# Block with SSD and convolution mixer, then a routed mixture of experts

A Trainium2 kernel in Tile, and a series of changes to it. Each change is traced through the code, then its result is given.

The kernel normalises and modulates 512 tokens, projects them through `w_in`, its `dt` columns aside, in three-term `float32r` products of high and low parts, and runs a chunked state-space branch beside a gated convolution branch. Large operands live in 8 KiB tiles of tag `u` in the `units` pool; `split` writes weight halves into three `whi` and three `wlo` slots, and the eight PSUM banks are shared out as `tr`, `pj`, `y` and `st`. After the output projection a router picks eight of 64 experts per token, and each expert gathers up to 128 rows of `h2_d` and scatters its weighted results to `y_d`. Experts with more than 128 tokens get extra blocks through `overflow`, nine static and the rest in a `For_i` loop. Dependencies tracked on tile and DRAM accesses, together with slot releases, order the engines and DMAs.

## The inputs

The reference program's inputs, by name, type and shape:

~~~text
x: float32 [1, 512, 1024]
c: float32 [1, 1024]
w_ada: float32 [1, 1024, 6144]
b_ada: float32 [1, 6144]
w_in: float32 [1, 1024, 11296]
ssd_conv_w: float32 [1, 4, 4096]
ssd_conv_b: float32 [1, 4096]
ssd_dt_bias: float32 [1, 32]
ssd_A_log: float32 [1, 32]
ssd_D: float32 [1, 32]
ssd_norm_w: float32 [1, 2048]
w_ssd_out: float32 [1, 2048, 1024]
sc_conv_w: float32 [1, 3, 1024]
w_sc_out: float32 [1, 1024, 1024]
w_o: float32 [1, 1024, 1024]
ln1_g: float32 [1, 1024]
ln1_b: float32 [1, 1024]
router_w: float32 [1, 1024, 64]
router_bias: float32 [1, 64]
w_gate: float32 [1, 64, 1024, 256]
w_up: float32 [1, 64, 1024, 256]
w_down: float32 [1, 64, 256, 1024]
sh_gate: float32 [1, 1024, 256]
sh_up: float32 [1, 1024, 256]
sh_down: float32 [1, 256, 1024]
ln2_g: float32 [1, 1024]
ln2_b: float32 [1, 1024]
~~~

## The kernel

This version passes the check below.

~~~python
from contextlib import ExitStack
import concourse.bass as bass
import concourse.tile as tile
from concourse import mybir
from concourse._compat import with_exitstack
F32 = mybir.dt.float32
FR = mybir.dt.float32r
BF = mybir.dt.bfloat16
I32 = mybir.dt.int32
AF = mybir.ActivationFunctionType
OP = mybir.AluOpType
AX = mybir.AxisListType
PSUM = bass.MemoryType.PSUM
DRAM = bass.MemoryType.DRAM
T, D, P = 512, 1024, 128
KD = D // P
NT = T // P
NH, G, NS, HP = 32, 8, 128, 4
E, FE = 64, 256
ALPHA = 2.0 ** 0.25
EPS = 1e-5
NUNIT = 14
NOVS = 9
C_Z, C_X, C_B, C_C, C_DT = 0, 2048, 4096, 5120, 6144
C_SB, C_SC, C_SH, C_GA, C_GB = 6176, 7200, 8224, 9248, 10272
NCOL = 11296
@with_exitstack
def block_kernel(ctx: ExitStack, tc: tile.TileContext, a, out, dbg=None):
    nc = tc.nc
    dbg = dbg or {}
    V, S, PE, GP, SY = nc.vector, nc.scalar, nc.tensor, nc.gpsimd, nc.sync
    def dump(name, ap):
        if name in dbg:
            SY.dma_start(dbg[name], ap)
    const = ctx.enter_context(tc.tile_pool(name="const", bufs=1))
    up = ctx.enter_context(tc.tile_pool(name="units", bufs=NUNIT))
    dram = ctx.enter_context(tc.tile_pool(name="dram", bufs=1, space=DRAM))
    ps = ctx.enter_context(tc.tile_pool(name="ps", bufs=1, space=PSUM))
    def bank(tag, bufs, dt=F32):
        return ps.tile([P, 512], dt, name="ps_" + tag, tag=tag, bufs=bufs)
    def unit(shape, dt=F32):
        t_ = up.tile([P, 2048], dt, name="u", tag="u")
        if len(shape) == 1:
            return t_
        return t_.rearrange("p (a b) -> p a b", a=shape[0])
    def rw(x):
        return x.bitcast(F32)
    jp = const.tile([P, P], F32, name="jp")
    GP.iota(jp, pattern=[[1, P]], base=0, channel_multiplier=-1, allow_small_or_imprecise_dtypes=True)
    ident = const.tile([P, P], F32, name="ident")
    V.tensor_scalar(ident, jp, 0.0, None, op0=OP.is_equal)
    tri = const.tile([P, P], F32, name="tri")
    V.tensor_scalar(tri, jp, 0.0, None, op0=OP.is_ge)
    ones = const.tile([P, P], F32, name="ones")
    V.memset(ones, 1.0)
    ones_g = const.tile([P, P], F32, name="ones_g")
    V.memset(ones_g, 1.0 / 256.0)
    epsc = const.tile([P, 1], F32, name="epsc")
    V.memset(epsc, EPS)
    def transpose(o, i, n=P):
        return PE.transpose(o, i, ident[:n, :n])
    def matmul3(o, lh, ll, rh, rl, start, stop):
        PE.matmul(o, lh, rh, start=start, stop=False)
        PE.matmul(o, lh, rl, start=False, stop=False)
        PE.matmul(o, ll, rh, start=False, stop=stop)
    def rows_bcast(ap, n, parts=P):
        return bass.AP(tensor=ap.tensor, offset=ap.offset, ap=[[0, parts], [1, n]])
    cv = const.tile([P, P], F32, name="cv")
    SY.dma_start(cv[:8, :], a["c"].rearrange("o (k p) -> (o k) p", p=P))
    cps = bank("tr", 2)
    transpose(cps[:, :8], cv[:8, :], 8)
    cs = const.tile([P, KD], F32, name="cs")
    S.activation(cs, cps[:, :8], AF.Silu)
    x_sb = {}
    ada_cm = tc.tile_pool(name="adap", bufs=2)
    ada_p = ada_cm.__enter__()
    early = tc.tile_pool(name="early", bufs=1)
    ep = early.__enter__()
    for t in range(NT):
        if t % 2 == 0:
            xu = unit([2, D])
        x_sb[t] = xu[:, t % 2]
        SY.dma_start(x_sb[t], a["x"][0, t * P:(t + 1) * P, :])
    mod_d = dram.tile([12, 512], F32, name="mod_d")
    def ada(j0, pool, nm):
        acc = bank("pj", 3)
        for k in range(KD):
            w = unit([2048])
            SY.dma_start(w, a["w_ada"][0, k * P:(k + 1) * P, j0 * 512:(j0 + 4) * 512])
            for j in range(4):
                PE.matmul(acc[32 * j:32 * j + 1, :], cs[:, k:k + 1], w[:, j * 512:(j + 1) * 512],
                          start=(k == 0), stop=(k == KD - 1), tile_position=(0, 32 * j))
        res = pool.tile([P, 512], F32, name=nm, tag=nm)
        bada = pool.tile([P, 512], F32, name=nm, tag=nm)
        V.memset(res, 0.0)
        for j in range(4):
            SY.dma_start(bada[32 * j:32 * j + 1, :], a["b_ada"][:, (j0 + j) * 512:(j0 + j + 1) * 512])
            V.tensor_tensor(res[32 * j:32 * j + 1, :], acc[32 * j:32 * j + 1, :],
                            bada[32 * j:32 * j + 1, :], op=OP.add)
        return res
    def ada_rows(j0):
        res = ada(j0, wkp, "wk")
        for j in range(4):
            SY.dma_start(mod_d[j0 + j:j0 + j + 1, :], res[32 * j:32 * j + 1, :])
    m0 = ada(0, ada_p, "ada")
    mcol_ps = bank("tr", 2)
    for q in range(4):
        transpose(mcol_ps[:, q * P:(q + 1) * P], m0[:, q * P:(q + 1) * P])
    mcol = mcol_ps.rearrange("p (q j i) -> p q j i", q=4, j=4)
    sh1 = const.tile([P, KD], F32, name="sh1")
    sc1 = const.tile([P, KD], F32, name="sc1")
    for j in range(2):
        V.tensor_copy(sh1[:, 4 * j:4 * j + 4], mcol[:, :, j, 0])
        V.tensor_scalar(sc1[:, 4 * j:4 * j + 4], mcol[:, :, 2 + j, 0], 1.0, None, op0=OP.add)
    def ln_stats(pool, src):
        st = pool.tile([P, 2, 6], F32, name="bst", bufs=2)
        for i in range(2):
            V.bn_stats(st[:, i, :], src[:, i * 512:(i + 1) * 512])
        mv = pool.tile([P, 2], F32, name="mv", bufs=2)
        V.bn_aggr(mv, st)
        rs = pool.tile([P, 1], F32, name="rs", bufs=2)
        S.activation(rs, mv[:, 1:2], AF.Sqrt, bias=epsc, scale=1.0)
        rstd = pool.tile([P, 1], F32, name="rstd", bufs=2)
        V.reciprocal(rstd, rs)
        return mv[:, 0:1], rstd
    hu = [(unit([4, T], FR), unit([4, T], FR)) for _ in range(2)]
    def hh(k):
        return hu[k // 4][0][:, k % 4, :]
    def hl(k):
        return hu[k // 4][1][:, k % 4, :]
    for t in range(NT):
        mu, rstd = ln_stats(ep, x_sb[t])
        V.tensor_scalar(x_sb[t], x_sb[t], mu, rstd, op0=OP.subtract, op1=OP.mult)
    wdt = ep.tile([P, KD, NH], F32, name="wdt")
    with nc.allow_non_contiguous_dma(reason="narrow columns"):
        SY.dma_start(wdt, a["w_in"][0, :, C_DT:C_DT + NH].rearrange("(k p) n -> p k n", p=P))
    dtp = bank("pj", 3)
    for k in range(KD):
        tp = bank("tr", 2)
        for t in range(NT):
            transpose(tp[:, t * P:(t + 1) * P], x_sb[t][:, k * P:(k + 1) * P])
        hr = ep.tile([P, T], F32, name="hr", bufs=4)
        V.tensor_scalar(hr, tp, sc1[:, k:k + 1], sh1[:, k:k + 1], op0=OP.mult, op1=OP.add)
        S.activation(hh(k), hr, AF.Copy)
        V.tensor_tensor(hl(k), hr, rw(hh(k)), op=OP.subtract)
        j = k % 4
        PE.matmul(dtp[32 * j:32 * j + 32, :], wdt[:, k, :], hr, start=(k < 4), stop=(k >= 4),
                  tile_position=(0, 32 * j))
    dtb = ep.tile([P, NH], F32, name="dtb")
    SY.dma_start(dtb, rows_bcast(a["ssd_dt_bias"], NH))
    alog = ep.tile([P, NH], F32, name="alog")
    SY.dma_start(alog, rows_bcast(a["ssd_A_log"], NH))
    aneg = ep.tile([P, NH], F32, name="aneg")
    S.activation(aneg, alog, AF.Exp)
    V.tensor_scalar(aneg, aneg, -1.0, None, op0=OP.mult)
    dts = ep.tile([P, T], F32, name="dts")
    S.activation(dts, dtp, AF.Copy)
    dtt = bank("tr", 2)
    for t in range(NT):
        transpose(dtt[:, t * P:(t + 1) * P], dts[:, t * P:(t + 1) * P])
    dt = const.tile([P, NT, NH], F32, name="dt")
    V.tensor_reduce(dt, dtt.rearrange("p (t j h) -> p t h j", t=NT, j=4), axis=AX.X, op=OP.add)
    V.tensor_tensor(dt, dt, dtb[:, None, :].to_broadcast([P, NT, NH]), op=OP.add)
    u = ep.tile([P, NT, NH], F32, name="sp_u")
    S.activation(u, dt, AF.Abs)
    S.activation(u, u, AF.Exp, scale=-1.0)
    w1 = ep.tile([P, NT, NH], F32, name="sp_w")
    V.tensor_scalar(w1, u, 1.0, None, op0=OP.add)
    lw = ep.tile([P, NT, NH], F32, name="sp_l")
    S.activation(lw, w1, AF.Ln)
    er = ep.tile([P, NT, NH], F32, name="sp_e")
    V.tensor_scalar(er, w1, 1.0, None, op0=OP.subtract)
    V.tensor_tensor(er, u, er, op=OP.subtract)
    rc = ep.tile([P, NT, NH], F32, name="sp_r")
    V.reciprocal(rc, w1)
    V.tensor_tensor(er, er, rc, op=OP.mult)
    V.tensor_tensor(lw, lw, er, op=OP.add)
    V.scalar_tensor_tensor(dt, dt, 0.0, lw, op0=OP.max, op1=OP.add)
    dA = ep.tile([P, NT, NH], F32, name="dA")
    V.tensor_tensor(dA, dt, aneg[:, None, :].to_broadcast([P, NT, NH]), op=OP.mult)
    cps2 = bank("tr", 2)
    PE.matmul(cps2[:, :P], tri, dA.rearrange("p t h -> p (t h)"), start=True, stop=True)
    PE.matmul(cps2[:, P:2 * P], ones, dA.rearrange("p t h -> p (t h)"), start=True, stop=True)
    acs = const.tile([P, NT, NH], F32, name="acs")
    V.tensor_copy(acs, cps2[:, :P].rearrange("p (t h) -> p t h", t=NT))
    cdec = const.tile([P, NT, NH], F32, name="cdec")
    S.activation(cdec, cps2[:, P:2 * P].rearrange("p (t h) -> p t h", t=NT), AF.Exp)
    sdec = const.tile([P, NT, NH], F32, name="sdec")
    V.tensor_tensor(sdec, cps2[:, P:2 * P].rearrange("p (t h) -> p t h", t=NT), acs, op=OP.subtract)
    S.activation(sdec, sdec, AF.Exp)
    atp = bank("tr", 2)
    transpose(atp[:, :P], acs.rearrange("p t h -> p (t h)"))
    acT = ep.tile([P, P], F32, name="acT")
    V.tensor_copy(acT, atp[:, :P])
    acs_d = dram.tile([NT * NH, P], F32, name="acs_d")
    SY.dma_start(acs_d, acT)
    dump("dt", dt)
    dump("acs", acs)
    vr = ep.tile([P, 2, P], F32, name="vr")
    SY.dma_start(vr[:, 0, :], a["ssd_conv_w"][0].rearrange("k (t p) -> (k t) p", p=P))
    SY.dma_start(vr[0:32, 1, :], a["ssd_conv_b"].rearrange("o (t p) -> (o t) p", p=P))
    SY.dma_start(vr[32:48, 1, :], a["ssd_norm_w"].rearrange("o (t p) -> (o t) p", p=P))
    SY.dma_start(vr[48:72, 1, :], a["sc_conv_w"][0].rearrange("k (t p) -> (k t) p", p=P))
    vps = bank("tr", 2)
    transpose(vps[:, :P], vr[:, 0, :])
    transpose(vps[:, P:P + 72], vr[:72, 1, :], 72)
    cw = const.tile([P, 4, 32], F32, name="cw")
    V.tensor_copy(cw, vps[:, :P].rearrange("p (k t) -> p k t", k=4))
    vec = const.tile([P, 72], F32, name="vec")
    V.tensor_copy(vec, vps[:, P:P + 72])
    cb, nw = vec[:, 0:32], vec[:, 32:48]
    scw = vec[:, 48:72].rearrange("p (k t) -> p k t", k=3)
    dall = ep.tile([P, NH], F32, name="dall")
    SY.dma_start(dall, rows_bcast(a["ssd_D"], NH))
    dcol = const.tile([P, 16], F32, name="dcol")
    V.tensor_copy(dcol[0:64, :], dall[0:64].rearrange("p (t h) -> p t h", h=2)[:, :, 0])
    V.tensor_copy(dcol[64:128, :], dall[64:128].rearrange("p (t h) -> p t h", h=2)[:, :, 1])
    early.__exit__(None, None, None)
    ada_cm.__exit__(None, None, None)
    wsp = ctx.enter_context(tc.tile_pool(name="wsp", bufs=3))
    wkp = ctx.enter_context(tc.tile_pool(name="wk", bufs=6))
    work_cm = tc.tile_pool(name="work", bufs=1)
    work = work_cm.__enter__()
    def wk():
        return wkp.tile([P, T], F32, name="wk")
    def load_cols(w, c0, ncol):
        v = unit([2048])[:, :KD * ncol].rearrange("p (k n) -> p k n", k=KD)
        SY.dma_start(v, w[:, c0:c0 + ncol].rearrange("(k p) n -> p k n", p=P))
        return v
    def split(src):
        n = src.shape[1:]
        hi = wsp.tile([P, *n], FR, name="whi", tag="whi")
        lo = wsp.tile([P, *n], FR, name="wlo", tag="wlo")
        S.activation(hi, src, AF.Copy)
        V.tensor_tensor(lo, src, rw(hi), op=OP.subtract)
        return hi, lo
    def proj(src, o, xh, xl):
        hi, lo = split(src)
        for k in range(KD):
            matmul3(o, hi[:, k, :], lo[:, k, :], xh(k), xl(k), k == 0, k == KD - 1)
    class Cols:
        def __init__(self):
            self.r = {}
        def load(self, c0, n):
            v = load_cols(a["w_in"][0], c0, n * P)
            for i in range(n):
                self.r[c0 + i * P] = v[:, :, i * P:(i + 1) * P]
        def proj(self, c0, o):
            proj(self.r.pop(c0), o, hh, hl)
    win = Cols()
    yst, sst = {}, {}
    def ssd_load(g):
        win.load(C_X + g * 256, 2)
        win.load(C_B + g * P, 1)
        win.load(C_C + g * P, 1)
        win.load(C_Z + g * 256, 2)
        od = work.tile([P, 2, NT - 1, P], F32, name="od")
        for i in range(2):
            for q in range(2):
                s2 = acs_d[g * HP + 2 * i + q:g * HP + 2 * i + q + 1, :]
                SY.dma_start(od[64 * q:64 * q + 64, i],
                             bass.AP(tensor=s2.tensor, offset=s2.offset + NH * P,
                                     ap=[[0, 64], [NH * P, NT - 1], [1, P]]))
        sst[g] = {"od": od}
    def ssd_proj(g):
        d = sst[g]
        for nm, c0, tl in (("x0", C_X + g * 256, 2 * g), ("x1", C_X + g * 256 + P, 2 * g + 1),
                           ("B", C_B + g * P, 16 + g), ("C", C_C + g * P, 24 + g)):
            o = bank("pj", 3)
            win.proj(c0, o)
            acc = wk()
            S.activation(acc, o, AF.Identity, bias=cb[:, tl:tl + 1], scale=cw[:, 3, tl:tl + 1])
            for s in (1, 2, 3):
                V.scalar_tensor_tensor(acc[:, s:], o[:, :T - s], cw[:, 3 - s, tl:tl + 1], acc[:, s:],
                                       op0=OP.mult, op1=OP.add)
            r = work.tile([P, T], F32, name="xbc", bufs=8)
            S.activation(r, acc, AF.Silu)
            d[nm] = r
            yield
        for i in range(2):
            o = bank("pj", 3)
            win.proj(C_Z + g * 256 + i * P, o)
            r = work.tile([P, T], F32, name="zs", bufs=4)
            S.activation(r, o, AF.Silu)
            d["z%d" % i] = r
            yield
    def ssd_core(g):
        d = sst[g]
        x = (d["x0"], d["x1"])
        BT, CT, od = d["B"], d["C"], d["od"]
        hs = slice(g * HP, (g + 1) * HP)
        S.activation(od, od, AF.Exp)
        st_a = {}
        def front(c):
            cs_ = slice(c * P, (c + 1) * P)
            last = c == NT - 1
            bc = work.tile([P, HP, P], F32, name="bc", bufs=2)
            src = acs_d[c * NH + g * HP:c * NH + (g + 1) * HP, :]
            SY.dma_start(bc, bass.AP(tensor=src.tensor, offset=src.offset, ap=[[0, P], [P, HP], [1, P]]))
            tp = bank("tr", 2)
            transpose(tp[:, 0:P], x[0][:, cs_])
            transpose(tp[:, P:256], x[1][:, cs_])
            if not last:
                transpose(tp[:, 256:384], BT[:, cs_])
            PE.matmul(tp[:, 384:512], BT[:, cs_], CT[:, cs_], start=True, stop=True)
            X = work.tile([P, HP, 64], F32, name="X", bufs=2)
            V.tensor_tensor(X, tp[:, 0:256].rearrange("p (h q) -> p h q", h=HP),
                            dt[:, c, hs, None].to_broadcast([P, HP, 64]), op=OP.mult)
            cbm = work.tile([P, P], F32, name="cbm", bufs=2)
            V.tensor_tensor(cbm, tp[:, 384:512], tri, op=OP.mult)
            Bt = Xd = None
            if not last:
                Bt = work.tile([P, P], F32, name="Bt", bufs=2)
                S.activation(Bt, tp[:, 256:384], AF.Copy)
                Xd = work.tile([P, HP, 64], F32, name="Xd", bufs=2)
                V.tensor_tensor(Xd, X, sdec[:, c, hs, None].to_broadcast([P, HP, 64]), op=OP.mult)
            e = work.tile([P, HP, P], F32, name="esc", bufs=2)
            for h in range(HP):
                V.tensor_scalar(e[:, h, :], bc[:, h, :], acs[:, c, g * HP + h:g * HP + h + 1], 0.0,
                                op0=OP.subtract, op1=OP.min)
            S.activation(e, e, AF.Exp)
            V.tensor_tensor(e, e, cbm[:, None, :].to_broadcast([P, HP, P]), op=OP.mult)
            st_a[c] = (X, Xd, Bt, e)
        S_prev = [None]
        yt = work.tile([P, 2, NT, P], F32, name="yt", bufs=1)
        def back(c):
            X, Xd, Bt, e = st_a.pop(c)
            if c == 0:
                d["yp"] = [bank("y", 2) for _ in range(2)]
            yp = d["yp"]
            for h in range(HP):
                PE.matmul(yp[h // 2][64 * (h % 2):64 * (h % 2) + 64, c * P:(c + 1) * P],
                          X[:, h, :], e[:, h, :], start=True, stop=True)
            sp_ = bank("st", 1)
            if c > 0:
                for i in range(2):
                    PE.matmul(sp_[:, 256 + i * P:256 + (i + 1) * P], S_prev[0][:, i * P:(i + 1) * P],
                              CT[:, c * P:(c + 1) * P], start=True, stop=True)
            if c < NT - 1:
                PE.matmul(sp_[:, 0:256], Bt, Xd.rearrange("p h q -> p (h q)"), start=True, stop=True)
                Sn = work.tile([P, 256], F32, name="Sst", bufs=2)
                if c == 0:
                    V.tensor_copy(Sn, sp_[:, 0:256])
                else:
                    for h in range(HP):
                        q = slice(h * 64, h * 64 + 64)
                        V.scalar_tensor_tensor(Sn[:, q], S_prev[0][:, q],
                                               cdec[:, c, g * HP + h:g * HP + h + 1], sp_[:, q],
                                               op0=OP.mult, op1=OP.add)
            if c > 0:
                V.tensor_tensor(yt[:, :, c], sp_[:, 256:512].rearrange("p (i l) -> p i l", i=2),
                                od[:, :, c - 1], op=OP.mult)
            if c < NT - 1:
                S_prev[0] = Sn
        front(0)
        yield
        for c in range(NT):
            if c + 1 < NT:
                front(c + 1)
            back(c)
            yield
        yp = d["yp"]
        ssp = bank("tr", 2)
        gt = []
        for i in range(2):
            y = wk()
            V.scalar_tensor_tensor(y, x[i], dcol[:, 2 * g + i:2 * g + i + 1], yp[i], op0=OP.mult, op1=OP.add)
            V.tensor_tensor(y[:, P:], y[:, P:], yt[:, i, 1:].rearrange("p c l -> p (c l)"), op=OP.add)
            V.tensor_tensor(y, y, d["z%d" % i], op=OP.mult)
            sq = wk()
            S.activation(sq, y, AF.Square)
            PE.matmul(ssp, ones_g, sq, start=(i == 0), stop=(i == 1))
            gt.append(y)
        rr = wk()
        S.activation(rr, ssp, AF.Sqrt, bias=epsc, scale=1.0)
        V.reciprocal(rr, rr)
        for i in range(2):
            tl = 2 * g + i
            if tl % 4 == 0:
                d0 = (unit([4, T], FR), unit([4, T], FR))
                for q in range(4):
                    yst[tl + q] = (d0[0][:, q, :], d0[1][:, q, :])
            yh, yl = yst[tl]
            V.scalar_tensor_tensor(gt[i], gt[i], nw[:, tl:tl + 1], rr, op0=OP.mult, op1=OP.mult)
            S.activation(yh, gt[i], AF.Copy)
            V.tensor_tensor(yl, gt[i], rw(yh), op=OP.subtract)
        yield
    yau = [unit([4, T]) for _ in range(2)]
    def ya(j):
        return yau[j // 4][:, j % 4, :]
    def ya_part(qt):
        w = a["w_ssd_out"][0, qt * 512:(qt + 1) * 512]
        for j in range(KD):
            if j % 4 == 0:
                v = unit([4, 512])
                SY.dma_start(v, w[:, j * P:j * P + 512].rearrange("(k p) n -> p k n", p=P))
            o = bank("pj", 3)
            hi, lo = split(v[:, :, (j % 4) * P:(j % 4 + 1) * P])
            for k in range(4):
                yh, yl = yst[4 * qt + k]
                matmul3(o, hi[:, k, :], lo[:, k, :], yh, yl, k == 0, k == 3)
            if qt == 0:
                S.activation(ya(j), o, AF.Copy)
            else:
                V.tensor_tensor(ya(j), ya(j), o, op=OP.add)
            yield
    vst = {}
    def sc_conv(j):
        if j % 2 == 0:
            for base in (C_SC, C_SH, C_SB):
                win.load(base + j * P, 2)
        pc = bank("pj", 3)
        win.proj(C_SC + j * P, pc)
        c_sb = wk()
        S.activation(c_sb, pc, AF.Copy)
        yield
        ph = bank("pj", 3)
        win.proj(C_SH + j * P, ph)
        pr = wk()
        V.tensor_tensor(pr, ph, c_sb, op=OP.mult)
        uu = c_sb
        S.activation(uu, pr, AF.Copy, scale=scw[:, 2, j:j + 1])
        for s in (1, 2):
            V.scalar_tensor_tensor(uu[:, s:], pr[:, :T - s], scw[:, 2 - s, j:j + 1], uu[:, s:],
                                   op0=OP.mult, op1=OP.add)
        yield
        pb = bank("pj", 3)
        win.proj(C_SB + j * P, pb)
        V.tensor_tensor(uu, pb, uu, op=OP.mult)
        if j % 4 == 0:
            d0 = (unit([4, T], FR), unit([4, T], FR))
            for q in range(4):
                vst[j + q] = (d0[0][:, q, :], d0[1][:, q, :])
        vh, vl = vst[j]
        S.activation(vh, uu, AF.Copy)
        V.tensor_tensor(vl, uu, rw(vh), op=OP.subtract)
        yield
    def sc_all():
        for j in range(KD):
            yield from sc_conv(j)
    def drain(g):
        for _ in g:
            pass
    def zipper(*its):
        its = list(its)
        while its:
            for it in list(its):
                try:
                    next(it)
                except StopIteration:
                    its.remove(it)
    ssd_load(0)
    drain(ssd_proj(0))
    for g in range(1, G):
        ssd_load(g)
        its = [ssd_proj(g), ssd_core(g - 1)]
        if g % 2 and g > 1:
            its.append(ya_part(g // 2 - 1))
        zipper(*its)
        if g in (2, 4):
            ada_rows(2 * g)
    sc_g = sc_all()
    core = ssd_core(G - 1)
    for _ in core:
        next(sc_g)
    work_cm.__exit__(None, None, None)
    late_cm = tc.tile_pool(name="late", bufs=1)
    late = late_cm.__enter__()
    drain(ya_part(3))
    drain(sc_g)
    mu_ = [(late.tile([P, 4, T], FR, name="mh", bufs=2), late.tile([P, 4, T], FR, name="ml", bufs=2))
           for _ in range(2)]
    sgb = [unit([4, T]) for _ in range(2)]
    for j in range(KD):
        if j % 2 == 0:
            win.load(C_GA + j * P, 2)
            win.load(C_GB + j * P, 2)
        pg = bank("pj", 3)
        win.proj(C_GA + j * P, pg)
        sg = wk()
        S.activation(sg, pg, AF.Sigmoid)
        V.tensor_tensor(ya(j), ya(j), sg, op=OP.mult)
        pg = bank("pj", 3)
        win.proj(C_GB + j * P, pg)
        S.activation(sgb[j // 4][:, j % 4, :], pg, AF.Sigmoid)
    def bvec(src):
        v = late.tile([P, D], F32, name="bv", bufs=1)
        SY.dma_start(v, src)
        return v
    def mod_row(j):
        s2 = mod_d[j:j + 1, :]
        return bass.AP(tensor=s2.tensor, offset=s2.offset, ap=[[0, P], [1, D]])
    wo = []
    scv = [load_cols(a["w_sc_out"][0], 0, 256)]
    g1b = bvec(mod_row(4))
    xr = []
    for j in range(KD):
        if j % 2 == 0:
            if j + 2 < KD:
                scv.append(load_cols(a["w_sc_out"][0], (j + 2) * P, 256))
            v = scv[j // 2]
        po = bank("pj", 3)
        proj(v[:, :, (j % 2) * P:(j % 2 + 1) * P], po, lambda k: vst[k][0], lambda k: vst[k][1])
        sg = wk()
        V.tensor_tensor(sg, po, sgb[j // 4][:, j % 4, :], op=OP.mult)
        V.tensor_tensor(sg, sg, ya(j), op=OP.add)
        mh, ml = mu_[j // 4][0][:, j % 4, :], mu_[j // 4][1][:, j % 4, :]
        S.activation(mh, sg, AF.Copy)
        V.tensor_tensor(ml, sg, rw(mh), op=OP.subtract)
        if j % 2 == 0:
            q = j // 2
            r = unit([2, D])
            SY.dma_start(r, a["w_o"][0, q * 256:(q + 1) * 256, :].rearrange("(k p) n -> p k n", p=P))
            if q < 3:
                hi, lo = unit([2, D], FR), unit([2, D], FR)
            else:
                hi, lo = late.tile([P, 2, D], FR, name="woh"), late.tile([P, 2, D], FR, name="wol")
        i = j % 2
        S.activation(hi[:, i], r[:, i], AF.Copy)
        V.tensor_tensor(lo[:, i], r[:, i], rw(hi[:, i]), op=OP.subtract)
        wo.append((hi[:, i], lo[:, i]))
    if "mg" in dbg:
        for i in range(2):
            SY.dma_start(dbg["mg"][:, 4 * i:4 * i + 4, :], rw(mu_[i][0]))
    xr = [unit([2, D]) for _ in range(2)]
    def xrow(t):
        return xr[t // 2][:, t % 2]
    for t in range(NT):
        SY.dma_start(xrow(t), a["x"][0, t * P:(t + 1) * P, :])
    vecs = {}
    for nm, src in (("ln1_g", rows_bcast(a["ln1_g"], D)), ("ln1_b", rows_bcast(a["ln1_b"], D)),
                    ("sc2", mod_row(8)), ("sh2", mod_row(6))):
        if len(vecs) % 2 == 0:
            vu = unit([2, D])
        vecs[nm] = vu[:, len(vecs) % 2]
        SY.dma_start(vecs[nm], src)
    GP.tensor_scalar(vecs["sc2"], vecs["sc2"], 1.0, None, op0=OP.add)
    for t in range(NT):
        ts_ = slice(t * P, (t + 1) * P)
        for n in range(2):
            o = bank("pj", 3)
            ns_ = slice(n * 512, (n + 1) * 512)
            for k in range(KD):
                matmul3(o, mu_[k // 4][0][:, k % 4, ts_], mu_[k // 4][1][:, k % 4, ts_],
                        wo[k][0][:, ns_], wo[k][1][:, ns_], k == 0, k == KD - 1)
            tm = wk()
            V.tensor_tensor(tm, o, g1b[:, ns_], op=OP.mult)
            V.scalar_tensor_tensor(xrow(t)[:, ns_], xrow(t)[:, ns_], ALPHA, tm, op0=OP.mult, op1=OP.add)
    late_cm.__exit__(None, None, None)
    moe = ctx.enter_context(tc.tile_pool(name="moe", bufs=1))
    h2_d = dram.tile([T, D], F32, name="h2_d")
    y_d = dram.tile([T * 8, D], F32, name="y_d")
    iota1 = moe.tile([P, P], BF, name="iota1")
    GP.iota(iota1, pattern=[[1, P]], base=1, channel_multiplier=0, allow_small_or_imprecise_dtypes=True)
    iota_e = moe.tile([P, E], F32, name="iota_e")
    GP.iota(iota_e, pattern=[[1, E]], base=0, channel_multiplier=0, allow_small_or_imprecise_dtypes=True)
    pcol = moe.tile([P, 1], F32, name="pcol")
    GP.iota(pcol, pattern=[[0, 1]], base=0, channel_multiplier=1, allow_small_or_imprecise_dtypes=True)
    stri = moe.tile([P, P], BF, name="stri")
    V.tensor_scalar(stri, jp, 0.0, None, op0=OP.is_gt)
    onesb = moe.tile([P, P], BF, name="onesb")
    V.memset(onesb, 1.0)
    identb = moe.tile([P, P], BF, name="identb")
    V.tensor_copy(identb, ident)
    glt = moe.tile([P, 8, 8], F32, name="glt")
    GP.iota(glt, pattern=[[1, 8], [-1, 8]], base=0, channel_multiplier=0, allow_small_or_imprecise_dtypes=True)
    V.tensor_scalar(glt, glt, 0.0, None, op0=OP.is_gt)
    rwt = moe.tile([P, KD, E], F32, name="rwt")
    SY.dma_start(rwt, a["router_w"][0].rearrange("(p k) e -> p k e", k=KD))
    rbias = moe.tile([P, E], F32, name="rbias")
    SY.dma_start(rbias, rows_bcast(a["router_bias"], E))
    selb = moe.tile([P, NT, E], BF, name="selb")
    posm = moe.tile([P, NT, E], F32, name="posm")
    gate = moe.tile([P, NT, E], F32, name="gate")
    krank = moe.tile([P, NT, E], F32, name="krank")
    NOTOK = 8192.0
    pay = moe.tile([P, NT, E, 12], BF, name="pay")
    V.memset(pay, 0.0)
    def fill_pay(dst, t):
        n = dst.shape[1]
        V.tensor_copy(dst[:, :, 0], pcol.to_broadcast([P, n]))
        V.memset(dst[:, :, 1], float(t * P))
        V.memset(dst[:, :, 2], -NOTOK)
        V.tensor_scalar(dst[:, :, 4], pcol.to_broadcast([P, n]), 8.0, None, op0=OP.mult)
        V.memset(dst[:, :, 5], float(t * 8 * P))
        V.memset(dst[:, :, 7], -NOTOK)
    for t in range(NT):
        fill_pay(pay[:, t], t)
    def split3(dst, g, tmp):
        V.tensor_copy(dst[..., 0], g)
        V.tensor_tensor(tmp, g, dst[..., 0], op=OP.subtract)
        V.tensor_copy(dst[..., 1], tmp)
        V.tensor_tensor(dst[..., 2], tmp, dst[..., 1], op=OP.subtract)
    def load_gu(wg, wu):
        us = []
        for q in range(2):
            r = unit([4, 512])
            for i, w in enumerate((wg, wu)):
                SY.dma_start(r[:, :, i * FE:(i + 1) * FE],
                             w.rearrange("(p k) n -> p k n", k=KD)[:, 4 * q:4 * q + 4, :])
            us.append(r)
        return us
    def load_d(wd):
        r = unit([2, D])
        SY.dma_start(r, wd.rearrange("(p k) n -> p k n", k=2))
        return r
    def split_gu(us):
        return [split(us[q // 2][:, 2 * (q % 2):2 * (q % 2) + 2, :]) for q in range(4)]
    def xsplit(src_ap):
        xu = unit([2, D], FR)
        hi, lo = (xu[:, i].rearrange("p (k n) -> p k n", k=KD) for i in range(2))
        sv = src_ap.rearrange("p (d k) -> p k d", k=KD)
        tps = []
        for q in range(2):
            tp = bank("tr", 2)
            for k in range(4):
                transpose(tp[:, k * P:(k + 1) * P], sv[:, 4 * q + k, :])
            tv = tp.rearrange("p (k n) -> p k n", k=4)
            S.activation(hi[:, 4 * q:4 * q + 4, :], tv, AF.Copy)
            V.tensor_tensor(lo[:, 4 * q:4 * q + 4, :], tv, rw(hi[:, 4 * q:4 * q + 4, :]), op=OP.subtract)
            tps.append(tv)
        return hi, lo, tps
    def gateup(xh, xl, wgu):
        o = bank("pj", 3)
        for k in range(KD):
            wh, wl = wgu[k // 2]
            matmul3(o, xh[:, k, :], xl[:, k, :], wh[:, k % 2, :], wl[:, k % 2, :], k == 0, k == KD - 1)
        return act_t(o)
    def act_t(o):
        sg = moe.tile([P, FE], F32, name="sg", bufs=2)
        S.activation(sg, o[:, :FE], AF.Silu)
        act = moe.tile([P, FE], F32, name="act", bufs=2)
        V.tensor_tensor(act, sg, o[:, FE:], op=OP.mult)
        tp = bank("tr", 2)
        av = act.rearrange("p (f j) -> p j f", j=2)
        for j in range(2):
            transpose(tp[:, j * P:(j + 1) * P], av[:, j, :])
        aw = wkp.tile([P, 4, P], FR, name="wkr", tag="wk")
        ah, al = aw[:, 0:2], aw[:, 2:4]
        tv = tp[:, :256].rearrange("p (j n) -> p j n", j=2)
        S.activation(ah, tv, AF.Copy)
        V.tensor_tensor(al, tv, rw(ah), op=OP.subtract)
        return ah, al
    def down(ah, al, wdn):
        os_ = []
        for n in range(2):
            o = bank("y", 2)
            for j in range(2):
                wh, wl = wdn[j]
                matmul3(o, ah[:, j, :], al[:, j, :], wh[:, n * 512:(n + 1) * 512],
                        wl[:, n * 512:(n + 1) * 512], j == 0, j == 1)
            os_.append(o)
        return os_
    ras = [unit([2, D]) for _ in range(2)]
    def ra(t):
        return ras[t // 2][:, t % 2]
    def norm(r):
        mu, rstd = ln_stats(moe, r)
        nb = moe.tile([P, 1], F32, name="nb", bufs=2)
        V.scalar_tensor_tensor(nb, mu, -1.0, rstd, op0=OP.mult, op1=OP.mult)
        S.activation(r, r, AF.Identity, bias=nb, scale=rstd)
    shw = load_gu(a["sh_gate"][0], a["sh_up"][0])
    shd = load_d(a["sh_down"][0])
    xts = []
    for t in range(NT):
        r = xrow(t)
        norm(r)
        V.tensor_tensor(r, r, vecs["ln1_g"], op=OP.mult)
        V.tensor_tensor(r, r, vecs["ln1_b"], op=OP.add)
        if t == 0:
            dump("x1", r)
        S.activation(ra(t), r, AF.Copy, scale=ALPHA)
        norm(r)
        V.tensor_tensor(r, r, vecs["sc2"], op=OP.mult)
        V.tensor_tensor(r, r, vecs["sh2"], op=OP.add)
        SY.dma_start(h2_d[t * P:(t + 1) * P, :], r)
        xh, xl, tps = xsplit(r)
        xts.append((xh, xl))
        hr = moe.tile([P, KD, P], F32, name="hrt", tag="ys", bufs=2)
        for q in range(2):
            S.activation(hr[:, 4 * q:4 * q + 4, :], tps[q], AF.Copy)
        lp = bank("st", 1)
        for k in range(KD):
            PE.matmul(lp[:, :E], hr[:, k, :], rwt[:, k, :], start=(k == 0), stop=(k == KD - 1))
        sc = moe.tile([P, E], F32, name="r_sc", bufs=2)
        S.activation(sc, lp[:, :E], AF.Sigmoid)
        bi = moe.tile([P, E], F32, name="r_bi", bufs=1)
        V.tensor_tensor(bi, sc, rbias, op=OP.add)
        srt = moe.tile([P, 8, 8], F32, name="r_srt", bufs=1)
        for g in range(8):
            V.max(srt[:, g, :], bi[:, g * 8:(g + 1) * 8])
        gs = moe.tile([P, 8], F32, name="r_gs", bufs=1)
        V.tensor_tensor(gs, srt[:, :, 0], srt[:, :, 1], op=OP.add)
        gt = moe.tile([P, 8, 8], F32, name="r_gt", bufs=1)
        eq = moe.tile([P, 8, 8], F32, name="r_eq", bufs=1)
        a_, b_ = gs[:, None, :].to_broadcast([P, 8, 8]), gs[:, :, None].to_broadcast([P, 8, 8])
        V.tensor_tensor(gt, a_, b_, op=OP.is_gt)
        V.tensor_tensor(eq, a_, b_, op=OP.is_equal)
        V.tensor_tensor(eq, eq, glt, op=OP.mult)
        V.tensor_tensor(gt, gt, eq, op=OP.add)
        rk = moe.tile([P, 8], F32, name="r_rk", bufs=1)
        V.tensor_reduce(rk, gt, axis=AX.X, op=OP.add)
        V.tensor_scalar(rk, rk, 4.0, 2.0, op0=OP.is_lt, op1=OP.mult)
        V.tensor_scalar(rk, rk, 1.0, 1e38, op0=OP.subtract, op1=OP.mult)
        V.tensor_tensor(bi.rearrange("p (g i) -> p g i", g=8), bi.rearrange("p (g i) -> p g i", g=8),
                        rk[:, :, None].to_broadcast([P, 8, 8]), op=OP.min)
        top = moe.tile([P, 8], F32, name="r_top", bufs=1)
        V.max(top, bi)
        V.match_replace(bi, in_to_replace=top, in_values=bi, imm_value=-3e38)
        sel = moe.tile([P, E], F32, name="r_sel", bufs=1)
        V.tensor_scalar(sel, bi, -2e38, None, op0=OP.is_lt)
        V.tensor_copy(selb[:, t], sel)
        sm = moe.tile([P, 1], F32, name="r_sm", bufs=2)
        V.scalar_tensor_tensor(gate[:, t], sc, 1.0, sel, op0=OP.mult, op1=OP.mult, accum_out=sm)
        V.reciprocal(sm, sm)
        V.tensor_scalar(gate[:, t], gate[:, t], sm, 2.5, op0=OP.mult, op1=OP.mult)
        pp = bank("st", 1)
        for t2 in range(t + 1):
            PE.matmul(pp[:, :E], onesb if t2 < t else stri, selb[:, t2], start=(t2 == 0), stop=(t2 == t))
        V.scalar_tensor_tensor(posm[:, t], pp[:, :E], 1.0, sel, op0=OP.add, op1=OP.mult)
        sT = bank("tr", 2, BF)
        PE.transpose(sT[:E, :P], selb[:, t], identb)
        sTs = moe.tile([E, P], BF, name="r_sT", bufs=2)
        V.tensor_copy(sTs, sT[:E, :P])
        pk = bank("st", 1)
        PE.matmul(pk[:, :E], sTs, stri[:E, :E], start=True, stop=True)
        V.tensor_copy(krank[:, t], pk[:, :E])
        V.tensor_copy(pay[:, t, :, 6], krank[:, t])
        tmp = moe.tile([P, E], F32, name="r_tmp", bufs=1)
        split3(pay[:, t, :, 8:11], gate[:, t], tmp)
    g2u = unit([2, D])
    g2b = g2u[:, 0]
    SY.dma_start(g2b, mod_row(10))
    so = [bank("pj", 3) for _ in range(3)] + [bank("st", 1)]
    for q, (wh, wl) in enumerate(split_gu(shw)):
        for t in range(NT):
            for k in (2 * q, 2 * q + 1):
                matmul3(so[t], xts[t][0][:, k, :], xts[t][1][:, k, :], wh[:, k % 2, :], wl[:, k % 2, :],
                        k == 0, k == KD - 1)
    sas = [act_t(so[t]) for t in range(NT)]
    wdn = [split(shd[:, j]) for j in range(2)]
    for t in range(NT):
        os_ = down(*sas[t], wdn)
        for n in range(2):
            ns_ = slice(n * 512, (n + 1) * 512)
            tm = wk()
            V.tensor_tensor(tm, os_[n], g2b[:, ns_], op=OP.mult)
            GP.tensor_tensor(ra(t)[:, ns_], ra(t)[:, ns_], tm, op=OP.add)
    dump("posm", posm)
    dump("gate", gate)
    dump("krank", krank)
    cp = bank("st", 1)
    for t in range(NT):
        PE.matmul(cp[:, :E], onesb, selb[:, t], start=(t == 0), stop=(t == NT - 1))
    cnt = moe.tile([P, E], F32, name="cnt")
    V.tensor_copy(cnt, cp[:, :E])
    xtra = moe.tile([P, E], F32, name="xtra")
    V.tensor_scalar(xtra, cnt, 128.0, None, op0=OP.is_gt)
    for c in (256.0, 384.0):
        V.scalar_tensor_tensor(xtra, cnt, c, xtra, op0=OP.is_gt, op1=OP.add)
    xb = moe.tile([P, E], BF, name="xb")
    V.tensor_copy(xb, xtra)
    xT = bank("tr", 2, BF)
    PE.transpose(xT[:E, :P], xb, identb)
    xTs = moe.tile([E, P], BF, name="r_sT", bufs=2)
    V.tensor_copy(xTs, xT[:E, :P])
    sp0 = bank("st", 1)
    PE.matmul(sp0[:, :E], xTs, stri[:E, :E], start=True, stop=True)
    ostart = moe.tile([P, E], F32, name="ostart")
    V.tensor_copy(ostart, sp0[:, :E])
    oend = moe.tile([P, E], F32, name="oend")
    V.tensor_tensor(oend, ostart, xtra, op=OP.add)
    nov = moe.tile([P, 1], I32, name="nov")
    V.tensor_scalar(nov, oend[:, E - 1:E], float(NOVS), 0.0, op0=OP.subtract, op1=OP.max)
    NXG = 2
    xgs = [moe.tile([P, D], F32, name="xg%d" % i) for i in range(NXG)]
    for xg in xgs:
        GP.memset(xg, 0.0)
    nblk = [0]
    def slots(pcols, pays):
        oh = moe.tile([P, NT, P], BF, name="oh", bufs=2)
        ip = bank("st", 1)
        for t in range(NT):
            V.tensor_scalar(oh[:, t], iota1, pcols(t), None, op0=OP.is_equal)
            PE.matmul(ip[:, :12], oh[:, t], pays(t), start=(t == 0), stop=(t == NT - 1))
        red = moe.tile([P, 3], F32, name="red", bufs=3)
        V.tensor_reduce(red, ip[:, :12].rearrange("p (a b) -> p a b", b=4), axis=AX.X, op=OP.add)
        idx = moe.tile([P, 2], I32, name="idx", bufs=3)
        V.tensor_scalar(idx, red[:, 0:2], NOTOK, None, op0=OP.add)
        xg = xgs[nblk[0] % NXG]
        nblk[0] += 1
        GP.indirect_dma_start(out=xg, out_offset=None, in_=h2_d[:, :],
                              in_offset=bass.IndirectOffsetOnAxis(ap=idx[:, 0:1], axis=0),
                              bounds_check=T - 1, oob_is_err=False)
        return xg, idx, red
    def expert(xg, idx, red, us, ud):
        xh, xl, _ = xsplit(xg)
        ah, al = gateup(xh, xl, split_gu(us))
        os_ = down(ah, al, [split(ud[:, j]) for j in range(2)])
        ys = moe.tile([P, D], F32, name="ys", tag="ys", bufs=2)
        for n in range(2):
            S.activation(ys[:, n * 512:(n + 1) * 512], os_[n], AF.Copy, scale=red[:, 2:3])
        GP.indirect_dma_start(out=y_d[:, :],
                              out_offset=bass.IndirectOffsetOnAxis(ap=idx[:, 1:2], axis=0),
                              in_=ys, in_offset=None, bounds_check=T * 8 - 1, oob_is_err=False)
    def eload(e):
        return load_gu(a["w_gate"][0, e], a["w_up"][0, e]), load_d(a["w_down"][0, e])
    for e in range(E):
        us, ud = eload(e)
        xg, idx, red = slots(lambda t: posm[:, t, e:e + 1], lambda t: pay[:, t, e, :])
        expert(xg, idx, red, us, ud)
    def overflow(o):
        m = moe.tile([P, E], F32, name="o_m", bufs=1)
        V.tensor_scalar(m, ostart, o, None, op0=OP.is_le)
        V.scalar_tensor_tensor(m, oend, o, m, op0=OP.is_gt, op1=OP.mult)
        scr = moe.tile([P, NT, E], F32, name="o_s", bufs=1)
        acc = moe.tile([P, 2], F32, name="o_a", bufs=1)
        V.scalar_tensor_tensor(scr[:, 0], m, 1.0, iota_e, op0=OP.mult, op1=OP.mult, accum_out=acc[:, 0:1])
        V.scalar_tensor_tensor(scr[:, 0], m, 1.0, ostart, op0=OP.mult, op1=OP.mult, accum_out=acc[:, 1:2])
        ei = moe.tile([P, 1], I32, name="o_e", bufs=1)
        V.tensor_copy(ei, acc[:, 0:1])
        off = moe.tile([P, 1], F32, name="o_o", bufs=1)
        V.tensor_scalar(off, o, acc[:, 1:2], 1.0, op0=OP.subtract, op1=OP.add)
        V.tensor_scalar(off, off, 128.0, None, op0=OP.mult)
        mb_ = m[:, None, :].to_broadcast([P, NT, E])
        v3 = moe.tile([P, 3, NT], F32, name="o_v", bufs=1)
        for i, src in enumerate((posm, krank, gate)):
            V.tensor_tensor(scr, src, mb_, op=OP.mult)
            V.tensor_reduce(v3[:, i], scr, axis=AX.X, op=OP.add)
        V.tensor_scalar(v3[:, 0], v3[:, 0], off, None, op0=OP.subtract)
        po = moe.tile([P, NT, 12], BF, name="o_p", bufs=1)
        V.tensor_copy(po, pay[:, :, 0, :])
        V.tensor_copy(po[:, :, 6], v3[:, 1])
        tmp = moe.tile([P, NT], F32, name="o_t", bufs=1)
        split3(po[:, :, 8:11], v3[:, 2], tmp)
        er = nc.values_load(ei[0:1, 0:1], engines=[mybir.EngineType.SP], min_val=0, max_val=E - 1)
        ds = bass.ds(er, 1)
        us = load_gu(a["w_gate"][0, ds].rearrange("o d f -> (o d) f"),
                     a["w_up"][0, ds].rearrange("o d f -> (o d) f"))
        ud = load_d(a["w_down"][0, ds].rearrange("o d f -> (o d) f"))
        xg, idx, red = slots(lambda t: v3[:, 0, t:t + 1], lambda t: po[:, t, :])
        expert(xg, idx, red, us, ud)
    ocur = moe.tile([P, 1], F32, name="ocur")
    V.memset(ocur, 0.0)
    for o in range(NOVS):
        overflow(ocur)
        V.tensor_scalar(ocur, ocur, 1.0, None, op0=OP.add)
    nv = nc.values_load(nov[0:1, 0:1], min_val=0, max_val=32)
    with tc.For_i(0, nv, 1):
        overflow(ocur)
        V.tensor_scalar(ocur, ocur, 1.0, None, op0=OP.add)
    l2 = [unit([2, D])]
    ln2g, ln2b = l2[0][:, 0], l2[0][:, 1]
    SY.dma_start(ln2g, rows_bcast(a["ln2_g"], D))
    SY.dma_start(ln2b, rows_bcast(a["ln2_b"], D))
    g2u = unit([2, D])
    g2b = g2u[:, 0]
    SY.dma_start(g2b, mod_row(10))
    yv = y_d.rearrange("(t p k) d -> t p k d", t=NT, k=8)
    for t in range(NT):
        s_ = None
        for q in range(4):
            yr = unit([2, D])
            SY.dma_start(yr, yv[t][:, 2 * q:2 * q + 2, :])
            V.tensor_tensor(yr[:, 0], yr[:, 0], yr[:, 1], op=OP.add)
            if s_ is not None:
                V.tensor_tensor(yr[:, 0], yr[:, 0], s_, op=OP.add)
            s_ = yr[:, 0]
        V.tensor_tensor(s_, s_, g2b, op=OP.mult)
        V.tensor_tensor(s_, s_, ra(t), op=OP.add)
        mu, rstd = ln_stats(moe, s_)
        V.tensor_scalar(s_, s_, mu, rstd, op0=OP.subtract, op1=OP.mult)
        V.tensor_tensor(s_, s_, ln2g, op=OP.mult)
        V.tensor_tensor(s_, s_, ln2b, op=OP.add)
        SY.dma_start(out[0, t * P:(t + 1) * P, :], s_)
_INS = ["x", "c", "w_ada", "b_ada", "w_in", "ssd_conv_w", "ssd_conv_b", "ssd_dt_bias", "ssd_A_log", "ssd_D",
        "ssd_norm_w", "w_ssd_out", "sc_conv_w", "w_sc_out", "w_o", "ln1_g", "ln1_b", "router_w",
        "router_bias", "w_gate", "w_up", "w_down", "sh_gate", "sh_up", "sh_down", "ln2_g", "ln2_b"]
def kernel(**inputs):
    import numpy as np
    import concourse.bacc as bacc
    from concourse.bass_utils import run_bass_kernel_spmd
    nc = bacc.Bacc("TRN2", target_bir_lowering=False, num_devices=1)
    arrays, args = {}, {}
    for name in _INS:
        v = np.ascontiguousarray(inputs[name])
        arrays["in_%s_dram" % name] = v
        args[name] = nc.dram_tensor("in_%s_dram" % name, v.shape, mybir.dt.from_np(v.dtype),
                                    kind="ExternalInput").ap()
    out = nc.dram_tensor("out_0_dram", (1, T, D), F32, kind="ExternalOutput").ap()
    with tile.TileContext(nc) as tc:
        block_kernel(tc, args, out)
    r = run_bass_kernel_spmd(nc, [arrays], core_ids=[0])
    return r.results[0]["out_0_dram"]
~~~

## The check

Each version is built for the chip and then run in the instruction-level simulator with its race detector on. The run must end, and the outputs must be finite and agree with the reference within bounds. A version can fail by a data race (a PSUM bank conflict among them), a semaphore race, a deadlock, NaN or inf, wrong values, a read of memory that it has not written, or a refusal by the build. The simulator fills memory that was never written with NaN and refuses most reads of bytes that still belong to an earlier tile. Tile gives a tile its slot at its first write; tiles of one tag take their slots in the order in which the code first writes them, while other ready work may be reordered; a deadlock over slots is found when the kernel is built.

## Change 1, to the kernel above

~~~diff
--- before.py
+++ after.py
@@ -19,7 +19,7 @@
 E, FE = 64, 256
 ALPHA = 2.0 ** 0.25
 EPS = 1e-5
-NUNIT = 14
+NUNIT = 13
 NOVS = 9
 C_Z, C_X, C_B, C_C, C_DT = 0, 2048, 4096, 5120, 6144
 C_SB, C_SC, C_SH, C_GA, C_GB = 6176, 7200, 8224, 9248, 10272
~~~

The change lowers NUNIT, the number of slots behind tag `u` in the units pool, from 14 to 13. Two things are to be checked: whether the first write of `sgb[1]` in the gating loop can get a slot without waiting on work that depends on it, and whether `r`, `hi` and `lo` in the `w_o` loop can each get a slot the same way.

Ten `u` tiles are live in the gating loop: four behind `hu`, two behind `yau`, four behind `vst`. `sgb[0]` makes eleven, and the GA and GB loads of j=4 make thirteen. `sgb[1]` then needs a slot. The last reader of that GA tile is `split` at j=5, which needs only one of three `whi`/`wlo` slots, so `sgb[1]` gets its slot. The `w_o` tiles stand behind every gating load in the order of tag `u`, so their turn comes only once those loads have slots.

At j=6 both `sgb` tiles are held, which is twelve, and `win.load(C_GA + j * P, 2)` takes the thirteenth. `win.load(C_GB + j * P, 2)` needs a fourteenth. The GA tile is read again by `split` at j=7, whose `whi` is first written after the `whi` of j=6's GB `split`, and that one reads the GB tile. `hu` is read up to j=7's GB projection. `yau`, `vst` and `sgb` are read in the `w_sc_out` loop, whose `scv` loads queue behind GB. Every holder waits for the load that waits for them.

Verdict: it deadlocks.

Result: the version deadlocked.

~~~text
DeadlockException: Deadlock detected!
Tile u_5295 (needed by I-5296, InstDMACopy from kernel.py::228) is waiting for a slot of tag 'u' (without tag= or offset=, a tile's tag is its name) of pool 'units' (bufs=13); all of that tag's slots are held by u_168, u_169, u_170, u_171, u_373, u_374, u_3985, u_3986, u_4602, u_4603, u_4907, u_4908, u_5293.
If the tiles on a line above must be live at the same time, raise bufs= for their tag or give some of them another tag.
  line 891, in kernel: with tile.TileContext(nc) as tc:
~~~

## Change 2, to the kernel above

~~~diff
--- before.py
+++ after.py
@@ -805,11 +805,7 @@
                               in_=ys, in_offset=None, bounds_check=T * 8 - 1, oob_is_err=False)
     def eload(e):
         return load_gu(a["w_gate"][0, e], a["w_up"][0, e]), load_d(a["w_down"][0, e])
-    for e in range(E):
-        us, ud = eload(e)
-        xg, idx, red = slots(lambda t: posm[:, t, e:e + 1], lambda t: pay[:, t, e, :])
-        expert(xg, idx, red, us, ud)
-    def overflow(o):
+    def overflow(o, nm):
         m = moe.tile([P, E], F32, name="o_m", bufs=1)
         V.tensor_scalar(m, ostart, o, None, op0=OP.is_le)
         V.scalar_tensor_tensor(m, oend, o, m, op0=OP.is_gt, op1=OP.mult)
@@ -817,37 +813,50 @@
         acc = moe.tile([P, 2], F32, name="o_a", bufs=1)
         V.scalar_tensor_tensor(scr[:, 0], m, 1.0, iota_e, op0=OP.mult, op1=OP.mult, accum_out=acc[:, 0:1])
         V.scalar_tensor_tensor(scr[:, 0], m, 1.0, ostart, op0=OP.mult, op1=OP.mult, accum_out=acc[:, 1:2])
-        ei = moe.tile([P, 1], I32, name="o_e", bufs=1)
+        ei = moe.tile([P, 1], I32, name="o_e" + nm)
         V.tensor_copy(ei, acc[:, 0:1])
         off = moe.tile([P, 1], F32, name="o_o", bufs=1)
-        V.tensor_scalar(off, o, acc[:, 1:2], 1.0, op0=OP.subtract, op1=OP.add)
-        V.tensor_scalar(off, off, 128.0, None, op0=OP.mult)
+        V.tensor_scalar(off, acc[:, 1:2], -128.0, 128.0, op0=OP.mult, op1=OP.add)
+        if isinstance(o, float):
+            V.tensor_scalar(off, off, 128.0 * o, None, op0=OP.add)
+        else:
+            V.scalar_tensor_tensor(off, o, 128.0, off, op0=OP.mult, op1=OP.add)
         mb_ = m[:, None, :].to_broadcast([P, NT, E])
-        v3 = moe.tile([P, 3, NT], F32, name="o_v", bufs=1)
-        for i, src in enumerate((posm, krank, gate)):
+        v3 = moe.tile([P, 2, NT], F32, name="o_v", bufs=1)
+        pv = moe.tile([P, NT], F32, name="o_q" + nm)
+        for src, dst in ((posm, pv), (krank, v3[:, 0]), (gate, v3[:, 1])):
             V.tensor_tensor(scr, src, mb_, op=OP.mult)
-            V.tensor_reduce(v3[:, i], scr, axis=AX.X, op=OP.add)
-        V.tensor_scalar(v3[:, 0], v3[:, 0], off, None, op0=OP.subtract)
-        po = moe.tile([P, NT, 12], BF, name="o_p", bufs=1)
+            V.tensor_reduce(dst, scr, axis=AX.X, op=OP.add)
+        V.tensor_scalar(pv, pv, off, None, op0=OP.subtract)
+        po = moe.tile([P, NT, 12], BF, name="o_p" + nm)
         V.tensor_copy(po, pay[:, :, 0, :])
-        V.tensor_copy(po[:, :, 6], v3[:, 1])
+        V.tensor_copy(po[:, :, 6], v3[:, 0])
         tmp = moe.tile([P, NT], F32, name="o_t", bufs=1)
-        split3(po[:, :, 8:11], v3[:, 2], tmp)
+        split3(po[:, :, 8:11], v3[:, 1], tmp)
+        return po, pv, ei
+    def oload(ei):
         er = nc.values_load(ei[0:1, 0:1], engines=[mybir.EngineType.SP], min_val=0, max_val=E - 1)
         ds = bass.ds(er, 1)
         us = load_gu(a["w_gate"][0, ds].rearrange("o d f -> (o d) f"),
                      a["w_up"][0, ds].rearrange("o d f -> (o d) f"))
-        ud = load_d(a["w_down"][0, ds].rearrange("o d f -> (o d) f"))
-        xg, idx, red = slots(lambda t: v3[:, 0, t:t + 1], lambda t: po[:, t, :])
+        return us, load_d(a["w_down"][0, ds].rearrange("o d f -> (o d) f"))
+    ocur = moe.tile([P, 1], F32, name="ocur")
+    V.memset(ocur, float(NOVS))
+    ovs = []
+    for e in range(E):
+        us, ud = eload(e)
+        xg, idx, red = slots(lambda t: posm[:, t, e:e + 1], lambda t: pay[:, t, e, :])
         expert(xg, idx, red, us, ud)
-    ocur = moe.tile([P, 1], F32, name="ocur")
-    V.memset(ocur, 0.0)
-    for o in range(NOVS):
-        overflow(ocur)
-        V.tensor_scalar(ocur, ocur, 1.0, None, op0=OP.add)
+        if e >= 8 and len(ovs) < NOVS:
+            ovs.append(overflow(float(len(ovs)), str(len(ovs))))
+    for po, pv, ei in ovs:
+        us, ud = oload(ei)
+        expert(*slots(lambda t: pv[:, t:t + 1], lambda t: po[:, t, :]), us, ud)
     nv = nc.values_load(nov[0:1, 0:1], min_val=0, max_val=32)
     with tc.For_i(0, nv, 1):
-        overflow(ocur)
+        po, pv, ei = overflow(ocur, "x")
+        us, ud = oload(ei)
+        expert(*slots(lambda t: pv[:, t:t + 1], lambda t: po[:, t, :]), us, ud)
         V.tensor_scalar(ocur, ocur, 1.0, None, op0=OP.add)
     l2 = [unit([2, D])]
     ln2g, ln2b = l2[0][:, 0], l2[0][:, 1]
~~~

The change prepares the NOVS static overflow blocks during the expert loop, with constant block numbers, runs their experts afterwards, and starts `ocur` at NOVS. Two things are to be checked: whether each block's `po`, `pv` and `ei` keep their own bytes until `oload` and `slots` read them, and whether the rewritten `off` and the new `ocur` give every block its former number and offset.

`overflow` names three tiles by block: `"o_e" + nm`, `"o_q" + nm` and `"o_p" + nm`. A tile without `tag=` has its name as tag, and `moe` has `bufs=1`, so blocks 0 to 8 own 27 tags of one slot each and `"x"` owns three more. One call, at e = 8 to 16, writes each set, and no other static block shares its tags. The shared scratch (`o_m`, `o_s`, `o_a`, `o_o`, `o_v`, `o_t`) is consumed into `ei`, `pv` or `po` within its call. The lambdas run inside `slots` in the same iteration, so they see that iteration's `pv` and `po`.

With start = `acc[:, 1:2]`, the former offset is (o − start + 1)·128. The new lines give −128·start + 128 + 128·o, the same small integer, exact in fp32. Static blocks take 0.0 to 8.0; `nov` counts only blocks beyond nine, and `ocur` starts at 9.0, so the trips take 9, 10 and on. A static block past the total has `pv` = −128(o+1), matches nothing in `iota1`, and gets index 8192, which both bounds drop.

Verdict: it passes the check.

Result: the version passed the check.

## Change 3, to the kernel above

~~~diff
--- before.py
+++ after.py
@@ -635,8 +635,8 @@
         av = act.rearrange("p (f j) -> p j f", j=2)
         for j in range(2):
             transpose(tp[:, j * P:(j + 1) * P], av[:, j, :])
-        aw = wkp.tile([P, 4, P], FR, name="wkr", tag="wk")
-        ah, al = aw[:, 0:2], aw[:, 2:4]
+        ah = moe.tile([P, 2, P], FR, name="ah", bufs=4)
+        al = moe.tile([P, 2, P], FR, name="al", bufs=4)
         tv = tp[:, :256].rearrange("p (j n) -> p j n", j=2)
         S.activation(ah, tv, AF.Copy)
         V.tensor_tensor(al, tv, rw(ah), op=OP.subtract)
~~~

The change gives `act_t` separate `ah` and `al` tiles in the `moe` pool, four buffers each, in place of one shared tile of tag `wk`. Two things are to be checked: whether the `moe` pool with these added buffers fits in SBUF beside the other open pools, and whether four buffers hold every `ah` and `al` that `sas` keeps live until `down` reads them.

`early`, `adap`, `work` and `late` are closed when `moe` opens. Per partition, `units` holds 14 × 8 KiB = 112 KiB, `wsp` 2 × 3 × 4 KiB = 24 KiB, `wk` 6 × 2 KiB = 12 KiB and `const` about 6 KiB. In `moe`, `pay` is 6 KiB, `ys` 8, `xg0` and `xg1` 8, `sg` and `act` 4, and the remaining tiles about 15, so 41 KiB. Each `ah` or `al` buffer is 2 × 128 × 4 = 1 KiB, and eight add 8 KiB. The sum is about 203 KiB; the Trainium skill's page "SBUF — State Buffer" gives about 208 KiB usable, so the pool fits.

`sas = [act_t(so[t]) for t in range(NT)]` writes four `ah` and four `al` before any `down` reads one, which fills the four slots of each tag exactly. The fifth pair is first written in `expert` for e=0. It takes the slots of `sas[0]` once the matmuls of `down(*sas[0], wdn)` have read them. Besides `sas[0]` those need two `whi` and two `wlo` slots for `wdn` and the `y` banks that `tm` drains, and nothing from the experts, so no circle forms.

Verdict: it passes the check.

Result: the version passed the check.
